# A change to a kernel

A Trainium2 kernel in Tile. Each change is traced through the code before it is run; then its result is given, and at the end why.

## The inputs

From the reference program:

~~~python
D_MODEL = 1024
BATCH = 1
SEQ = 256
DEPTH = 4
N_MIXERS = 4
N_HEADS = 8
HEAD_DIM = D_MODEL // N_HEADS
D_FF = 4 * D_MODEL
ROPE_THETA = 10000.0
NORM_EPS = 1e-6
NEG_INF = -1e30
NSA_KV_GROUPS = 2
NSA_HEADS_PER_GROUP = N_HEADS // NSA_KV_GROUPS
NSA_CMP_BLOCK = 32
NSA_CMP_STRIDE = 16
NSA_SEL_BLOCK = 64
NSA_SEL_TOPK = 16
NSA_WINDOW = 512
NSA_QBLOCK = 64
NSA_FORCE_BONUS = 1000.0
NSA_IN_DIM = N_HEADS * HEAD_DIM + 6 * NSA_KV_GROUPS * HEAD_DIM + 3 * N_HEADS
SB_QBLOCK = 128
CONV_WIDTH = 31
MOBA_BLOCK = 256
MOBA_TOPK = 3
MOBA_QBLOCK = 32
N_NSA = (DEPTH + 3) // 4
N_SB = (DEPTH + 2) // 4
N_CONV = (DEPTH + 1) // 4
N_MOBA = DEPTH // 4
kernel_name = 'hybrid_nsa_stickbreak_conformer_moba_trunk'
_drawn_inputs = setup_inputs
def setup_inputs(seed: int = 0) -> dict:
    key = jax.random.key(seed)
    keys = iter(jax.random.split(key, 32))
    def w(shape, fan_in):
        return jax.random.normal(next(keys), shape, jnp.float32) * (fan_in ** -0.5)
    def gain(shape):
        return 1.0 + 0.05 * jax.random.normal(next(keys), shape, jnp.float32)
    def small(shape, s):
        return s * jax.random.normal(next(keys), shape, jnp.float32)
    D, DH, L = D_MODEL, HEAD_DIM, NSA_CMP_BLOCK
    return {
        'x': jax.random.normal(next(keys), (BATCH, SEQ, D), jnp.float32),
        'attn_norm': gain((DEPTH, D)),
        'mlp_norm': gain((DEPTH, D)),
        'mlp_w_up': w((DEPTH, D, D_FF), D),
        'mlp_w_down': w((DEPTH, D_FF, D), D_FF),
        'nsa_w_in': w((N_NSA, D, NSA_IN_DIM), D),
        'nsa_q_norm': gain((N_NSA, DH)),
        'nsa_k_norm': gain((N_NSA, 3, DH)),
        'nsa_cmp_pos': small((N_NSA, 2, L, DH), 0.1),
        'nsa_w_cmp': w((N_NSA, 2, L, DH, DH), L * DH),
        'nsa_w_out': w((N_NSA, N_HEADS * DH, D), N_HEADS * DH),
        'sb_w_in': w((N_SB, D, 3 * N_HEADS * DH), D),
        'sb_w_out': w((N_SB, N_HEADS * DH, D), N_HEADS * DH),
        'conv_w_in': w((N_CONV, D, 2 * D), D),
        'conv_dw_w': w((N_CONV, CONV_WIDTH, D), CONV_WIDTH),
        'conv_dw_b': small((N_CONV, D), 0.02),
        'conv_ln_g': gain((N_CONV, D)),
        'conv_ln_b': small((N_CONV, D), 0.02),
        'conv_w_out': w((N_CONV, D, D), D),
        'moba_w_in': w((N_MOBA, D, 3 * N_HEADS * DH), D),
        'moba_q_norm': gain((N_MOBA, DH)),
        'moba_k_norm': gain((N_MOBA, DH)),
        'moba_w_out': w((N_MOBA, N_HEADS * DH, D), N_HEADS * DH),
    }
def setup_inputs(seed=0):
    import zlib
    import numpy as np
    out = dict(_drawn_inputs(seed))
    spreads = {}
    factors = {'nsa_q_norm': 3.948,
     'nsa_k_norm': 4.259,
     'conv_dw_b': 4.145,
     'conv_ln_g': 3.298,
     'conv_ln_b': 8.0,
     'moba_q_norm': 8.0,
     'moba_k_norm': 8.0}
    for name, (base, spread) in spreads.items():
        noise = np.random.default_rng([zlib.crc32(name.encode()), seed]).standard_normal(out[name].shape)
        drawn = base * np.exp(spread * noise) if base else spread * noise
        out[name] = __import__('jax').numpy.asarray(drawn.astype(out[name].dtype))
    for name, factor in factors.items():
        out[name] = (out[name] * factor).astype(out[name].dtype)
    return out
~~~

## The kernel

This version passes the check below. Parts that the changes do not touch are left out, as marked.

~~~python
import math
from contextlib import ExitStack
import numpy as np
import concourse.bass as bass
import concourse.tile as tile
from concourse import mybir
from concourse._compat import with_exitstack
F32 = mybir.dt.float32
F32R = mybir.dt.float32r
AF = mybir.ActivationFunctionType
ALU = mybir.AluOpType
AX = mybir.AxisListType
P = 128
S = 256
D = 1024
NT = S // P
KT = D // P
DFF = 4096
NH = 8
DH = 128
EPS = 1e-6
SCALE = DH ** -0.5
NEG = -1e30
CW = 31
NEG_SUM = -1e20
HU = 144
CONV_PLAN = (
# ... lines 28 to 30 left out
    (("stack", 3),),
    (("stack", 4), ("fetch", 0)),
    (("stack", 5), ("fetch", 1), ("pe", 0), ("taps", 4)),
    (("stack", 6), ("fetch", 2), ("pe", 1), ("taps", 5), ("pe", 2), ("taps", 6), ("split", 0)),
    (("stack", 7), ("fetch", 3), ("rows", 0), ("rows", 1), ("pe", 3), ("taps", 7), ("pe", 4), ("rows", 2), ("rows", 3),
     ("pe", 5), ("split", 1), ("pe", 6), ("rows", 4), ("rows", 5), ("pe", 7), ("rows", 6), ("rows", 7)),
)
FILL = 11
EARLY = 2
LATE = 8
STEPS = ((0, 1), (1, 1), (2, 2), (4, 2), (6, 2))
TURNS = (6,)
UNITS = ((4, 0), (4, 1)) + tuple((h, t) for t in range(2) for h in range(5, 8))
M1 = 3
LAG = 1
UPF = 2
FIRST = 4
NSA_CHUNKS = (
# ... lines 49 to 55 left out
NSA_BASE = {"q": 0, "kc": 1024, "vc": 1280, "ks": 1536, "vs": 1792, "kw": 2048, "vw": 2304, "gates": 2560}
# ... lines 57 to 59 left out
def trunk(ctx: ExitStack, tc: tile.TileContext, A: dict, out: bass.AP):
    nc = tc.nc
    const = ctx.enter_context(tc.tile_pool(name="const", bufs=1))
    rawp = ctx.enter_context(tc.tile_pool(name="rawp", bufs=3))
    hlp = ctx.enter_context(tc.tile_pool(name="hlp", bufs=8))
    act = ctx.enter_context(tc.tile_pool(name="act", bufs=2))
    sm = ctx.enter_context(tc.tile_pool(name="sm", bufs=4))
    ps = ctx.enter_context(tc.tile_pool(name="ps", bufs=2, space=bass.MemoryType.PSUM))
    def bank(tag, name):
        return ps.tile([P, 512], F32, tag=tag, bufs=4 if tag == "B" else 2, name=name)
    def start_norm(i):
        n = Norm()
        n.g = gains[:, i]
        n.xT = act.tile([P, KT, 2, NT, P], F32R, tag="aT", name="xT")
        n.s2 = act.tile([P, S], F32, tag="s2", name="s2")
        return n
    def split(hi, lo, src):
        a = nc.scalar.copy(hi, src)
        return a, nc.vector.tensor_sub(lo, src, hi.bitcast(F32))
    def prep(n, m):
        gain_split(n, m)
        squares(n, m)
    def gain_split(n, m):
        hi = n.xT[:, m, 0].rearrange("p t c -> p (t c)")
        lo = n.xT[:, m, 1].rearrange("p t c -> p (t c)")
        nc.scalar.mul(hi, xr[:, m], n.g[:, m:m + 1])
        nc.vector.scalar_tensor_tensor(lo, xr[:, m], n.g[:, m:m + 1], hi.bitcast(F32), op0=ALU.mult, op1=ALU.subtract)
    def squares(n, m):
        if m == 0:
            nc.scalar.activation(n.s2, xr[:, m], AF.Square)
        else:
            sq = act.tile([P, S], F32, tag="sq", name="sq")
            nc.scalar.activation(sq, xr[:, m], AF.Square)
            nc.vector.tensor_add(n.s2, n.s2, sq)
    def token_stats(n, tag):
        o = bank(tag, "ms")
        for t in range(NT):
            nc.tensor.matmul(o[:, 2 * t:2 * t + 2], lhsT=n.s2[:, t * P:(t + 1) * P], rhs=mean[:, 0:2], start=t == 0,
                             stop=t == NT - 1, skip_group_check=True)
        n.me = sm.tile([P, NT], F32, tag="nme", name="nme")
        nc.vector.tensor_scalar(n.me, o[:, 0:2 * NT].rearrange("p (t c) -> p t c", c=2)[:, :, 0], EPS, None,
                                op0=ALU.add)
    def finish(m, o, n):
        nc.vector.tensor_add(xr[:, m], xr[:, m], o)
        prep(n, m)
    def rstd(n):
        r = sm.tile([P, NT], F32, tag="rstd", name="rstd")
        nc.gpsimd.tensor_tensor(r, n.me, nhalf[:, :NT], op=ALU.pow)
        return [r[:, t:t + 1] for t in range(NT)]
    def broadcast_rows(dst, cols, tag):
        o = bank(tag, "bc")
        for t in range(NT):
            nc.tensor.matmul(o[:, t * P:(t + 1) * P], lhsT=cols[t].to_broadcast([P, P]), rhs=ident, start=t == 0,
                             stop=t == NT - 1, skip_group_check=True)
        if dst is None:
            return o
        nc.scalar.copy(dst, o[:, :S])
    def piece(src, n, parts, before=None, raw=None):
        w = n // parts
        loaded = raw is not None
        if not loaded:
            raw = rawp.tile([P, 2048], F32, tag="raw", name="raw")
        if before is None and not loaded:
            nc.sync.dma_start(raw[:, :n], src)
        got = []
        for i in range(parts):
            wh = hlp.tile([P, 1024], F32R, tag="wh", name="wh")
            wl = hlp.tile([P, 1024], F32R, tag="wl", name="wl")
            r = raw[:, i * w:(i + 1) * w]
            if before is None:
                nc.scalar.copy(wh[:, :w], r)
                nc.vector.tensor_sub(wl[:, :w], r, wh[:, :w].bitcast(F32))
            else:
                for k in range(2):
                    h = slice(k * w // 2, (k + 1) * w // 2)
                    go = before()
                    nc.sync.dma_start(r[:, h], src[:, i * w + h.start:i * w + h.stop])
                    go()
                    nc.scalar.copy(wh[:, h], r[:, h])
                    nc.vector.tensor_sub(wl[:, h], r[:, h], wh[:, h].bitcast(F32))
            got.append((wh, wl))
        return got
    def col_chunk(w, off, width, before=None, halves=(0, 1), raw=None):
        views = []
        for half in halves:
            n = 4 * width
            for wh, wl in piece(w[:, off + half * n:off + (half + 1) * n], n, 2, before, None if half else raw):
                for k in range(2):
                    views.append((wh[:, k * width:(k + 1) * width], wl[:, k * width:(k + 1) * width]))
        return views
    waiting = []
    def flush():
        while waiting:
            waiting.pop(0)()
    def mm3(o, aT, kt, t, w, first, last):
        wh, wl = w
        nc.tensor.matmul(o, lhsT=aT[:, kt, 0, t, :], rhs=wh, start=first, stop=False)
        nc.tensor.matmul(o, lhsT=aT[:, kt, 0, t, :], rhs=wl, start=False, stop=False)
        nc.tensor.matmul(o, lhsT=aT[:, kt, 1, t, :], rhs=wh, start=False, stop=last)
    def proj(aT, views, width, tags):
        os_ = [bank(tag, "proj") for tag in tags]
        for kt in range(KT):
            if kt in TURNS and waiting:
                waiting.pop(0)()
            for t in range(NT):
                mm3(os_[t][:, :width], aT, kt, t, views[kt], kt == 0, kt == KT - 1)
        return os_
    def proj_T(aT, v, fs):
        os_ = [bank("B", "projT") for f in fs]
        for kt in range(KT):
            for part, width in enumerate((2 * S, S)):
                rhs = aT[:, kt] if part == 0 else aT[:, kt, 0]
                for o, f in zip(os_, fs):
                    nc.tensor.matmul(o[:, :width], lhsT=v[kt][part][:, f * P:(f + 1) * P], rhs=rhs,
                                     start=kt == 0 and part == 0, stop=kt == KT - 1 and part == 1)
        return os_
    def mm3_T(o, w, aT, kt, first, last):
        wh, wl = w
        nc.tensor.matmul(o, lhsT=wh, rhs=aT[:, kt, 0], start=first, stop=False, skip_group_check=True)
        nc.tensor.matmul(o, lhsT=wh, rhs=aT[:, kt, 1], start=False, stop=False, skip_group_check=True)
        nc.tensor.matmul(o, lhsT=wl, rhs=aT[:, kt, 0], start=False, stop=last, skip_group_check=True)
    class Acc:
        def __init__(self):
            self.b = {}
        def add(self, m, w, aT, kt, first, last):
            if m // 2 not in self.b:
                self.b[m // 2] = bank("AC"[m // 4], f"acc{m // 2}")
            fs = slice(m * P, (m + 1) * P)
            mm3_T(self.tile(m), (w[0][:, fs], w[1][:, fs]), aT, kt, first and m % 2 == 0, last)
        def tile(self, m):
            return self.b[m // 2][:, (m % 2) * S:(m % 2 + 1) * S]
    class Out:
        def __init__(self, aT, w, n, early=4):
            self.aT, self.n = aT, n
            self.w, self.src, self.raws = [], w, {}
            self.acc = Acc()
            if early:
                self.load(range(early))
        def load(self, parts):
            for i in parts:
                self.w += piece(self.src[:, i * 2048:(i + 1) * 2048], 2048, 2, raw=self.raws.get(i))
        def fetch(self, i, eng):
            self.raws[i] = rawp.tile([P, 2048], F32, tag="raw", name="raw")
            eng.dma_start(self.raws[i], self.src[:, i * 2048:(i + 1) * 2048])
        def go(self, kts, ms):
            last = KT - 1 in kts
            pairs = [(m, kt) for m in ms for kt in kts] if last else [(m, kt) for kt in kts for m in ms]
            for m, kt in pairs:
                self.acc.add(m, self.w[kt], self.aT, kt, kt == 0, kt == KT - 1)
                if kt == KT - 1:
                    finish(m, self.acc.tile(m), self.n)
    def mlp(i, n, nxt_i, side=None, raw=None):
        with tc.tile_pool(name=f"mlp{i}", bufs=2) as mp:
# ... lines 213 to 217 left out
            rinv = sm.tile([P, NT], F32, tag="rinv", name="rinv")
            if final:
                xs = [mp.tile([P, D], F32, tag=f"xs{t}", bufs=1, name=f"xs{t}") for t in range(NT)]
            def stats():
                token_stats(n, "B")
                nc.vector.reciprocal(rinv, n.me)
                if final:
                    for t in range(NT):
                        for c in range(2):
                            pt = bank("B", "xt")
                            for k in range(4):
                                nc.tensor.transpose(pt[:, k * P:(k + 1) * P], xr[:, 4 * c + k, t * P:(t + 1) * P],
                                                    ident)
                            nc.scalar.copy(xs[t][:, c * 512:(c + 1) * 512], pt)
            def add(t, h):
                y = mp.tile([P, 512], F32, tag="y", name="y")
                moved = nc.scalar.mul(y, rows[t, h], rinv[:, t:t + 1])
                def go():
                    pt = bank("A", "yT")
                    for k in range(4):
                        nc.tensor.transpose(pt[:, k * P:(k + 1) * P], y[:, k * P:(k + 1) * P], ident)
                    x = xr[:, 4 * h:4 * h + 4, t * P:(t + 1) * P]
                    nc.vector.tensor_add(x, x, pt.rearrange("p (a b) -> p a b", b=P))
                    if t == NT - 1:
                        for k in range(4):
                            gain_split(nxt, 4 * h + k)
                waiting.append(go)
                return moved
            def up(j):
                v = col_chunk(A[f"up{i}"], j * 4096, 512, raw=None if j else raw)
                s = mp.tile([P, 4, S], F32, tag="s", name="s")
                os_ = []
                for f in range(4):
# ... lines 251 to 253 left out
                    b = mp.tile([P, S], F32, tag="b", name="b")
                    nc.scalar.copy(b, o[:, S:])
                    nc.vector.tensor_add(s[:, f], o[:, :S], b)
                q = mp.tile([P, 4, S], F32, tag="q", name="q")
                nc.vector.scalar_tensor_tensor(q, s, 0.0, s, op0=ALU.max, op1=ALU.mult)
                u = mp.tile([P, 4, 2, NT, P], F32R, tag="u", name="u")
# ... lines 260 to 300 left out
    def gain_tables(eng, G, tabs, gains, gsw, n):
        st = rawp.tile([P, 2048], F32, tag="raw", name="tabs")
        g = st[:, :2 * n * DH].rearrange("p (i n d) -> p i n d", i=2, n=n)
        for i, a in enumerate((gains, gsw)):
            nc.sync.dma_start(g[:, i], bass.AP(tensor=a.tensor, offset=a.offset, ap=[[0, P], [DH, n], [1, DH]]))
        cs = st[:, 1024:].rearrange("p (t q i d) -> p t q i d", t=NT, q=2, i=2)
        nc.sync.dma_start(cs, tabs)
        for t in range(NT):
            for i in range(2):
                eng.tensor_tensor(G[:, t, i, 0], g[:, i, 0], cs[:, t, 0, i], op=ALU.mult)
                eng.tensor_tensor(G[:, t, i, 1:], g[:, i, 1:],
                                        cs[:, t, 1, i][:, None, :].to_broadcast([P, n - 1, DH]), op=ALU.mult)
    def swapped(a, nh):
        return bass.AP(tensor=a.tensor, offset=a.offset + 64, ap=[a.ap[0], [DH, nh], [-64, 2], [1, 64]])
    def head_sum(pool, v, nh, me, ss):
        sq = pool.tile([P, 4, DH], F32, tag="t2", bufs=3, name="sq")
        nc.scalar.activation(sq[:, :nh], v, AF.Square)
        nc.vector.tensor_reduce(ss, sq[:, :nh], axis=AX.X, op=ALU.add)
        nc.vector.tensor_scalar(ss, ss, me, None, op0=ALU.add)
    def head_scale(pool, v, nh, me, dst):
        ss = sm.tile([P, 4], F32, tag="ss", name="ss")
        head_sum(pool, v, nh, me, ss[:, :nh])
        nc.gpsimd.tensor_tensor(dst, ss[:, :nh], nhalf[:, :nh], op=ALU.pow)
    def head_scales(pool, os_, nh, he, joint=True):
        ss = sm.tile([P, NT, 4], F32, tag="ss2", name="ss2")
        got = []
        for t in range(NT):
            head_sum(pool, os_[t][:, :nh * DH].rearrange("p (h d) -> p h d", d=DH), nh, he[t], ss[:, t, :nh])
            if not joint:
                r = sm.tile([P, 4], F32, tag="rs", name="rs")
                nc.gpsimd.tensor_tensor(r[:, :nh], ss[:, t, :nh], nhalf[:, :nh], op=ALU.pow)
                got.append(r)
        if joint:
            rs = sm.tile([P, NT, 4], F32, tag="rs8", name="rs8")
# ... lines 335 to 338 left out
    def rope(pool, src, nh, g1, g2, shape4=None):
        m1 = pool.tile([P, 4, DH], F32, tag="m1", bufs=M1, name="m1")
        m2 = pool.tile([P, 4, DH], F32, tag="t2", bufs=3, name="m2")
# ... lines 342 to 355 left out
    def normed(pool, src, nh, rs):
        v = src.rearrange("p (h d) -> p h d", d=DH)
        qn = pool.tile([P, 4 * DH], F32, tag="t2", bufs=3, name="qn")
        nc.vector.tensor_tensor(qn[:, :nh * DH].rearrange("p (h d) -> p h d", d=DH), v,
                                rs[:, :nh, None].to_broadcast([P, nh, DH]), op=ALU.mult)
        return qn[:, :nh * DH]
    def head_eps(n):
        got = []
        for t in range(NT):
            e = sm.tile([P, 1], F32, tag="heps", name="heps")
            nc.vector.tensor_scalar(e, n.me[:, t:t + 1], DH * EPS, None, op0=ALU.mult)
            got.append(e)
        return got
    def nsa(n, first):
        aT = n.xT
        nxt = start_norm(4)
        with tc.tile_pool(name="nsa", bufs=1) as sp:
            G = sp.tile([P, NT, 2, 4, DH], F32, name="G")
            mks = sp.tile([P, 256], F32, name="mks")
            mk = sp.tile([P, 256], F32R, name="mk")
            diag2 = mk[:, None, :P].to_broadcast([P, 2, P])
            posT = sp.tile([P, 2, 32], F32, name="posT")
            qT = sp.tile([P, NH, S], F32, name="qT")
            kcat = sp.tile([P, 2, 544], F32, name="kcat")
            vv = sp.tile([P, NT, 2, 2, DH], F32, name="vv")
            gates = sp.tile([P, NT, NH, 3], F32, name="gates")
            rq = sp.tile([P, NT, NH], F32, name="rq")
            nrq = sp.tile([P, NT, NH], F32, name="nrq")
            vcmp = sp.tile([P, DH], F32, name="vcmp")
            wcmp = [sp.tile([P, P], F32, name=f"wcmp{i}") for i in range(3)]
            quarters = sp.tile([P, 32], F32, name="quarters")
            oT = act.tile([P, KT, 2, NT, P], F32R, tag="aT", name="oT")
            with tc.tile_pool(name="nsw", bufs=2) as wp:
                he, rx, nrx = [], [], []
                def stats():
                    token_stats(n, "B")
                    he.extend(head_eps(n))
                    rx.extend(rstd(n))
                    for t in range(NT):
                        r_ = sm.tile([P, 1], F32, tag="nrx", name="nrx")
                        nc.vector.tensor_scalar(r_, rx[t], -1.0, None, op0=ALU.mult)
                        nrx.append(r_)
                def transpose_to(dsts, srcs):
                    def go():
                        pt = bank("B", "pt")
                        for i, s_ in enumerate(srcs):
                            nc.tensor.transpose(pt[:, i * P:(i + 1) * P], s_, ident)
                        for d_, (a, b) in dsts:
                            v = pt[:, a * P:b * P].rearrange("p (a b) -> p a b", b=P)
                            if len(d_.shape) == 4:
                                v = v.rearrange("p a (n r) -> p a n r", r=16)
                            nc.scalar.copy(d_, v)
                    waiting.append(go)
                def queries(t, src, h0, nh):
                    v = src.rearrange("p (h d) -> p h d", d=DH)
                    head_scale(wp, v, nh, he[t], rq[:, t, h0:h0 + nh])
                    r = rope(wp, src, nh, G[:, t, 0, 0:1].to_broadcast([P, nh, DH]),
                             G[:, t, 1, 0:1].to_broadcast([P, nh, DH]))
                    nc.vector.tensor_scalar(nrq[:, t, h0:h0 + nh], rq[:, t, h0:h0 + nh], -1.0, None, op0=ALU.mult)
                    transpose_to([(qT[:, h0:h0 + nh, t * P:(t + 1) * P], (0, nh))], [r[:, h] for h in range(nh)])
                kcT = wp.tile([P, 2, 16, 36], F32, tag="kcT", bufs=1, name="kcT")
# ... lines 417 to 420 left out
                def chunk(ci):
                    width = (offs[ci + 1] - offs[ci]) // 8
                    if ci == 0:
                        views = col_chunk(A["nsa_w"], 0, width, first)
                        for m in range(KT):
                            squares(n, m)
                        ahead.extend(col_chunk(A["nsa_w"], offs[1], width, None, (0,)))
                        gain_tables(nc.vector, G, A["rope"], A["nsa_gain"], A["nsa_gsw"], 4)
                    elif ci == 1:
                        views = ahead + col_chunk(A["nsa_w"], offs[1], width, None, (1,))
                    else:
                        views = col_chunk(A["nsa_w"], offs[ci], width)
                    os_ = proj(aT, views, width, "AC")
                    for t in range(NT):
                        o = os_[t]
                        ts_ = slice(t * P, (t + 1) * P)
                        if not he:
                            stats()
                        if t == 0 and ci < 2:
                            rs = head_scales(wp, os_, 2 + 2 * ci, he)
                        if ci == 0:
                            kn = normed(wp, o[:, :256], 2, rs[t])
                            r = rope(wp, kn, 2, G[:, t, 0, 1:2].to_broadcast([P, 2, DH]),
                                     G[:, t, 1, 1:2].to_broadcast([P, 2, DH]))
                            vc = wp.tile([P, 2, DH], F32, tag="vc", name="vc")
                            nc.scalar.mul(vc, o[:, 256:].rearrange("p (a b) -> p a b", b=P), rx[t])
                            cols = [kcT[:, kv, :, 1 + 16 * t:17 + 16 * t].rearrange("p r (n g) -> p g n r", g=2)
                                    for kv in range(2)]
                            transpose_to([(cols[0], (0, 2)), (cols[1], (2, 4))],
                                         [r[:, 0], r[:, 1], vc[:, 0], vc[:, 1]])
                        elif ci == 1:
                            kn = normed(wp, o, 4, rs[t])
                            g1, g2 = ([G[:, t, i, 2 + k:3 + k].to_broadcast([P, 2, DH]) for k in range(2)]
                                      for i in range(2))
                            r = rope(wp, kn, 4, g1, g2, True)
                            base = 288 * t
                            transpose_to([(kcat[:, :, base:base + P], (0, 2)),
                                          (kcat[:, :, base + P:base + 2 * P], (2, 4))], [r[:, h] for h in range(4)])
                        elif ci == 2:
                            queries(t, o, 0, 4)
                        elif ci == 5:
                            queries(t, o[:, :384], 5, 3)
                        else:
                            g = ci - 3
                            nc.scalar.mul(vv[:, t, :, g], o[:, :256].rearrange("p (a b) -> p a b", b=P), rx[t])
                            if ci == 3:
                                gt = gates[:, t].rearrange("p a b -> p (a b)")
                                nc.scalar.activation(gt, o[:, 256:280], AF.Exp, scale=nrx[t])
                                nc.vector.tensor_scalar(gt, gt, 1.0, None, op0=ALU.add)
                            else:
                                queries(t, o[:, 256:384], 4, 1)
                def tables():
                    nc.sync.dma_start(mks, A["nsa_mask"])
                    nc.vector.tensor_copy(mk, mks)
                    nc.gpsimd.tensor_copy(identr, ident)
                    nc.sync.dma_start(posT, A["nsa_pos"])
                    nc.sync.dma_start(quarters, A["cmp_sum"])
                    nc.gpsimd.memset(kcT[:, :, :, 34:36], 0.0)
                    for z in [vcmp] + wcmp:
                        nc.gpsimd.memset(z, 0.0)
                    nc.gpsimd.tensor_copy(kcT[:, :, :, 0:34:33], posT.rearrange("p k (a r) -> p k r a", a=2))
                def compress(kv):
                    pc = bank("B", "pc")
                    for hf in range(2):
                        raw = rawp.tile([P, 2048], F32, tag="raw", name="rawc")
                        nc.sync.dma_start(raw, A["nsa_cmp"][:, kv, hf * 2048:(hf + 1) * 2048])
                        for k in range(16):
                            r, a = divmod(k, 2)
                            j = 64 * a + 32 * (r % 2)
                            nc.tensor.matmul(pc[j:j + 32, :DH], lhsT=kcT[:, kv, 8 * hf + r, 3 * a:3 * a + 32],
                                             rhs=raw[:, k * DH:(k + 1) * DH], start=hf == 0 and r < 2,
                                             stop=hf == 1 and r >= 6, skip_group_check=True)
                    part = wp.tile([P, DH], F32, tag="part", name="part")
                    nc.scalar.copy(part, pc[:, :DH])
                    pt = bank("B", "pt")
                    if kv == 0:
                        nc.tensor.matmul(pt[:, :32], lhsT=part, rhs=quarters, start=True, stop=True)
                        for g in range(2):
                            nc.scalar.copy(kcat[:, g, 256:288], pt[:, :32])
                    else:
                        nc.tensor.matmul(pt[:32, :DH], lhsT=quarters, rhs=part, start=True, stop=True)
                        nc.scalar.copy(vcmp[:32], pt[:32, :DH])
                def scores(h, t):
# ... lines 504 to 507 left out
                    mx = sm.tile([P, 3], F32, tag="mx", name="mx")
                    if t == 0:
                        s0 = bank("B", "sc")
                        nc.tensor.matmul(s0[:, 256:288], lhsT=identr, rhs=mk[:, P + 32 * g:][:, :32],
                                         start=True, stop=False, skip_group_check=True)
                        nc.tensor.matmul(s0[:, :256], lhsT=identr, rhs=diag2, start=False, stop=False,
                                         skip_group_check=True)
                        nc.tensor.matmul(s0[:, :288], lhsT=q, rhs=kcat[:, g, :288], start=False, stop=True,
                                         skip_group_check=True)
                        nc.vector.tensor_reduce(mx[:, 0:2], s0[:, :256].rearrange("p (a b) -> p a b", b=P),
                                                axis=AX.X, op=ALU.max)
                        views = [s0[:, :P], s0[:, P:256], s0[:, 256:288]]
                    else:
                        kb = kcat[:, g]
                        views = []
                        for br in range(2):
                            s0 = bank("B", f"sc{br}")
                            nc.tensor.matmul(s0[:, P:256], lhsT=identr, rhs=mk[:, :P], start=True, stop=False,
                                             skip_group_check=True)
                            if br == 0:
                                nc.tensor.matmul(s0[:, 256:288], lhsT=identr, rhs=mk[:, P + 64 + 32 * g:][:, :32],
                                                 start=False, stop=False, skip_group_check=True)
                                nc.tensor.matmul(s0[:, 256:288], lhsT=q, rhs=kb[:, 256:288], start=False, stop=False,
                                                 skip_group_check=True)
                                cmp_view = s0[:, 256:288]
                            rhs = bass.AP(tensor=kb.tensor, offset=kb.offset + br * P,
                                          ap=[kb.ap[0], [288, 2], [1, P]])
                            nc.tensor.matmul(s0[:, :256], lhsT=q, rhs=rhs, start=False, stop=True,
                                             skip_group_check=True)
                            nc.vector.tensor_reduce(mx[:, br:br + 1], s0[:, :256], axis=AX.X, op=ALU.max)
                            views.append(s0[:, :256])
                        views.append(cmp_view)
                    nc.vector.tensor_reduce(mx[:, 2:3], views[2], axis=AX.X, op=ALU.max)
                    nm = sm.tile([P, 3], F32, tag="nm", name="nm")
                    nc.vector.tensor_scalar(nm, mx, NEG_SUM, nr, op0=ALU.max, op1=ALU.mult)
                    pr = wp.tile([P, 544], F32, tag="pr", bufs=4, name="pr")
                    sums = sm.tile([P, 3], F32, tag="sums", name="sums")
# ... lines 545 to 547 left out
                    co = sm.tile([P, 3], F32, tag="co", name="co")
# ... lines 549 to 555 left out
                def mix(h, t, pr):
                    g = h // 4
                    nb = 1 + t
                    w = nb * P
                    pp = bank("C", "pp")
                    for i in range(2 * nb):
                        nc.tensor.transpose(pp[:, i * P:(i + 1) * P], pr[:, i * P:(i + 1) * P], ident)
                    PT = wp.tile([P, 4, P], F32, tag="PT", bufs=3, name="PT")
                    nc.scalar.copy(PT[:, :2 * nb], pp[:, :2 * w].rearrange("p (a b) -> p a b", b=P))
                    po = bank("C", "po")
                    nc.tensor.transpose(po[:32, :P], pr[:, 2 * w:2 * w + 32], ident)
                    PTc = wcmp[0]
                    wcmp.append(wcmp.pop(0))
                    nc.scalar.copy(PTc[:32], po[:32, :P])
                    ov = po[:, P:256]
                    for k in range(2 * nb):
                        nc.tensor.matmul(ov, lhsT=vv[:, k % nb, k // nb, g], rhs=PT[:, k], start=k == 0, stop=False)
                    nc.tensor.matmul(ov, lhsT=vcmp, rhs=PTc, start=False, stop=True)
                    split(oT[:, h, 0, t], oT[:, h, 1, t], ov)
                def attend(units, first=None):
                    held = []
                    for i, (h, t) in enumerate(units):
                        if first and i in first:
                            first[i]()
                        held.append((h, t, scores(h, t)))
                        if i >= LAG:
                            mix(*held.pop(0))
                    for u in held:
                        mix(*u)
                chunk(0)
                tables()
                chunk(1)
                chunk(2)
                compress(0)
                chunk(3)
                flush()
                attend([(h, t) for t in range(NT) for h in range(4)], {1: lambda: compress(1)})
                chunk(4)
                chunk(5)
                attend(UNITS, {1: lambda: waiting.pop(0)(), 2: flush})
                o = Out(oT, A["nsa_wo"], nxt)
                o.go(range(4), range(4))
                o.go(range(4, 8), range(4))
                o.go(range(4), range(4, 8))
                o.go(range(4, 8), range(4, 8))
        return nxt
    def stick(n):
        aT = n.xT
        nxt = start_norm(5)
        with tc.tile_pool(name="sb", bufs=1) as sp, tc.tile_pool(name="sbw", bufs=2) as wp:
            mkr = sp.tile([P, P], F32R, name="mkr")
            tri = sp.tile([P, 2, P], F32R, name="tri")
            st = wp.tile([P, 384], F32, tag="e", bufs=3, name="st")
            nc.sync.dma_start(st, A["sb_tri"])
            nc.vector.tensor_copy(mkr, st[:, :P])
            nc.vector.tensor_copy(tri, st[:, P:].rearrange("p (a b) -> p a b", b=P))
            qT = sp.tile([P, NH, S], F32, name="qT")
            kT = sp.tile([P, NH, S], F32, name="kT")
            vv = sp.tile([P, NT, D], F32, name="vv")
            rbc = sp.tile([P, S], F32, name="rbc")
            rx = []
            def stats():
                token_stats(n, "C")
                rx.extend(rstd(n))
                broadcast_rows(rbc, rx, "C")
            oT = act.tile([P, KT, 2, NT, P], F32R, tag="aT", name="oT")
            def heads_T(col, dst, h0, scale):
# ... lines 623 to 625 left out
                for f in range(4):
# ... lines 627 to 631 left out
                    b = wp.tile([P, S], F32, tag="b", name="b")
                    nc.scalar.copy(b, o[:, S:])
                    nc.vector.tensor_add(b, o[:, :S], b)
                    nc.vector.scalar_tensor_tensor(dst[:, h0 + f], b, scale, rbc, op0=ALU.mult, op1=ALU.mult)
            def values(col, hf):
                v = col_chunk(A["sb_w"], col * 4096, 512)
                os_ = proj(aT, v, 512, "AC")
                for t in range(NT):
                    nc.scalar.mul(vv[:, t, hf * 512:(hf + 1) * 512], os_[t], rx[t])
            def logits(h):
                z = bank("B", "z")[:, :384]
                nc.tensor.matmul(z[:, :S], lhsT=identr, rhs=mkr[:, None, :].to_broadcast([P, 2, P]), start=True,
                                 stop=False, skip_group_check=True)
                nc.tensor.matmul(z[:, P:], lhsT=kT[:, h, :P], rhs=qT[:, h], start=False, stop=False,
                                 skip_group_check=True)
                nc.tensor.matmul(z[:, :P], lhsT=kT[:, h, P:], rhs=qT[:, h, P:], start=False, stop=True,
                                 skip_group_check=True)
                e = wp.tile([P, 384], F32, tag="e", bufs=3, name="e")
                nc.scalar.activation(e, z, AF.Abs)
                nc.scalar.activation(e, e, AF.Exp, scale=-1.0)
                nc.scalar.activation(e, e, AF.Ln, bias=1.0)
                s_ = wp.tile([P, 384], F32, tag="sp", bufs=2, name="sp_")
                nc.vector.scalar_tensor_tensor(s_, z, 0.0, e, op0=ALU.max, op1=ALU.add)
                parts = wp.tile([P, 2, 384], F32R, tag="parts", bufs=4, name="parts")
# ... lines 656 to 658 left out
            def weights(z, parts):
                for i in range(2):
                    nc.tensor.matmul(z, lhsT=tri[:, 0], rhs=parts[:, i], start=False, stop=False,
                                     skip_group_check=True)
                    nc.tensor.matmul(z[:, S:], lhsT=tri[:, 1], rhs=parts[:, i, :P], start=False, stop=i == 1,
                                     skip_group_check=True)
                a = wp.tile([P, 384], F32, tag="a", bufs=4, name="a")
                nc.scalar.activation(a, z, AF.Exp)
                return a
            def mix(h, a):
                ov = bank("B", "ov")
                hs = slice(h * DH, (h + 1) * DH)
                nc.tensor.matmul(ov[:, :S], lhsT=vv[:, 0, hs], rhs=a[:, P:], start=True, stop=False)
                nc.tensor.matmul(ov[:, P:S], lhsT=vv[:, 1, hs], rhs=a[:, :P], start=False, stop=True)
                split(oT[:, h, 0], oT[:, h, 1], ov[:, :S].rearrange("p (t c) -> p t c", c=P))
# ... lines 674 to 691 left out
    def taps_tile(ch):
        w = tapp.tile([P, 8, 4, 32], F32, tag="taps", bufs=4, name="taps")
        nc.vector.tensor_tensor(w.rearrange("p g m (e q) -> p (g m e) q", q=16),
                                eye[:, None, :].to_broadcast([P, 64, 16]),
                                tp[:, ch, :, None].to_broadcast([P, 64, 16]), op=ALU.mult)
        taps[ch] = w
    def conv(n):
        aT = n.xT
        nxt = start_norm(6)
        with tc.tile_pool(name="cv", bufs=1) as sp, tc.tile_pool(name="cvw", bufs=2) as wp, \
                tc.tile_pool(name="cvd", bufs=2, space=bass.MemoryType.DRAM) as dp:
            cw = sp.tile([P, KT, 4], F32, name="cw")
            nc.sync.dma_start(cw, A["conv_small"])
            up = sp.tile([P, KT, 2, HU], F32, name="upad")
            nc.vector.memset(up[:, :, :, :15], 0.0)
            nc.vector.memset(up[:, :, :, 15 + P:], 0.0)
            us = sp.tile([P, KT, S], F32, name="us")
            st6 = sp.tile([P, KT, 6], F32, name="st6")
            mv = sp.tile([P, NT, 2], F32, name="mv")
            rbc = sp.tile([P, S], F32, name="rbc")
            oT = act.tile([P, KT, 2, NT, P], F32R, tag="aT", name="oT")
            ust, uc = {}, {}
            def stack(ch):
                dr = dp.tile([2, P, HU], F32, tag="dr", name="dr")
                last[:1] = [nc.scalar.dma_start(dr.rearrange("e p y -> p e y"), up[:, ch])]
                n = 8 * HU - 4
                st = wp.tile([P, 8 * HU], F32, tag="st", bufs=5, name="st")
                for e in range(2):
                    last[3] = nc.gpsimd.dma_start(st[64 * e:64 * e + 64, :n],
                                                  bass.AP(tensor=dr.tensor, offset=dr.offset + e * P * HU,
                                                          ap=[[8 * HU, 16], [1, 4], [1, n]]))
                ust[ch] = st
            def on_pe(ch):
                st = ust.pop(ch)
                o = bank("B", "cv")
                for h in range(2):
                    for m in range(4):
                        for c in range(4):
                            x = (4 * h + c) * HU + 4 * m
                            nc.tensor.matmul(o[32 * c:32 * c + 32, h * P:(h + 1) * P], lhsT=taps[ch][:, 4 * h + c, m],
                                             rhs=st[:, x:x + P], start=m == 0, stop=m == 3, skip_group_check=True)
                uc[ch] = wp.tile([P, 2, P], F32, tag="uc", bufs=3, name="uc")
                last[2] = nc.vector.tensor_tensor(uc[ch], o[:, :S].rearrange("p (h j) -> p h j", h=2),
                                        cw[:, ch, 0:2, None].to_broadcast([P, 2, P]), op=ALU.add)
            def by_token(ch):
                u = uc.pop(ch)
                pt = bank("AC"[ch % 2], "uT")
                for h in range(2):
                    nc.tensor.transpose(pt[:, h * P:(h + 1) * P], u[:, h], ident)
                nc.vector.bn_stats(st6[:, ch], pt[:, :S].rearrange("p (g e q) -> p g q e", e=2, q=16))
                nc.scalar.copy(us[:, ch], pt[:, :S])
# ... lines 743 to 745 left out
            def split_out(i):
                with tc.issue_after(last[1].ins), tc.issue_after(last[2].ins):
                    outs[0].load([i])
            def fetch(i):
                k = 0 if i < 3 else 3
                with tc.issue_after(last[k].ins):
                    outs[0].fetch(i, nc.gpsimd if k else nc.scalar)
            def run(work):
                for kind, what in work:
                    {"stack": stack, "pe": on_pe, "rows": by_token, "fetch": fetch, "split": split_out,
                 "taps": taps_tile}[kind](what)
            def gate(ch, o):
                ab = wp.tile([P, 2, S], F32, tag="ab", name="ab")
                nc.vector.tensor_tensor(ab, o.rearrange("p (a b) -> p a b", a=2),
                                        rbc[:, None, :].to_broadcast([P, 2, S]), op=ALU.mult)
                last[1] = nc.scalar.activation(ab[:, 1], ab[:, 1], AF.Sigmoid)
                a, b = (ab[:, i].rearrange("p (j e) -> p e j", e=2) for i in range(2))
                last[2] = nc.vector.tensor_mul(up[:, ch, :, 15:15 + P], a, b)
                run(CONV_PLAN[ch])
# ... lines 765 to 770 left out
                def products(f, kts):
                    for i in range(2):
                        fs = slice((2 * i + f) * P, (2 * i + f + 1) * P)
                        for kt in kts:
                            for m, (wi, xi) in enumerate(((0, 0), (0, 1), (1, 0))):
                                nc.tensor.matmul(os_[f][:, i * S:(i + 1) * S], lhsT=v[kt][wi][:, fs],
                                                 rhs=aT[:, kt, xi], start=kt == 0 and m == 0 and i == 0,
                                                 stop=kt == KT - 1 and m == 2, skip_group_check=True)
# ... lines 779 to 795 left out
            rs = sm.tile([P, NT], F32, tag="rstd", name="rs")
# ... lines 797 to 801 left out
            for c0, w in STEPS:
                h = slice(c0, c0 + w)
                un = wp.tile([P, 2, NT, P], F32, tag="ab", name="un")
# ... lines 805 to 809 left out
                ac = wp.tile([P, 2, S], F32, tag="ac", name="ac")
# ... lines 811 to 823 left out
            raw = rawp.tile([P, 2048], F32, tag="raw", name="raw")
# ... lines 825 to 829 left out
    def moba(n):
        aT = n.xT
        nxt = start_norm(7)
        with tc.tile_pool(name="mb", bufs=1) as sp:
            G = sp.tile([P, NT, 2, 2, DH], F32, name="G")
            qT = sp.tile([P, NH, S], F32, name="qT")
            kT = sp.tile([P, NH, S], F32, name="kT")
            vv = sp.tile([P, NT, D], F32, name="vv")
            mkr = sp.tile([P, P], F32R, name="mkr")
            rq = sp.tile([P, NT, NH], F32, name="rq")
            oT = act.tile([P, KT, 2, NT, P], F32R, tag="aT", name="oT")
            with tc.tile_pool(name="mbw", bufs=2) as wp:
                st = wp.tile([P, 384], F32, tag="p2", bufs=4, name="st")
                he, rx = [], []
                def stats():
                    token_stats(n, "B")
                    he.extend(head_eps(n))
                    rx.extend(rstd(n))
                def heads(col, dst, h0, ty):
# ... lines 849 to 854 left out
                    for t in range(NT):
# ... lines 856 to 867 left out
                        def go(r=r, t=t):
                            pt = bank("B", "pt")
                            for h in range(4):
                                nc.tensor.transpose(pt[:, h * P:(h + 1) * P], r[:, h], ident)
                            nc.scalar.copy(dst[:, h0:h0 + 4, t * P:(t + 1) * P], pt.rearrange("p (a b) -> p a b", b=P))
                        waiting.append(go)
                def values(col, hf):
                    v = col_chunk(A["moba_w"], col * 4096, 512)
                    os_ = proj(aT, v, 512, "AC")
                    for t in range(NT):
                        nc.scalar.mul(vv[:, t, hf * 512:(hf + 1) * 512], os_[t], rx[t])
                def weights(h):
                    sc = bank("B", "sc")
                    nc.tensor.matmul(sc[:, P:384], lhsT=identr, rhs=mkr[:, None, :].to_broadcast([P, 2, P]), start=True,
                                     stop=False, skip_group_check=True)
                    nc.tensor.matmul(sc[:, :S], lhsT=qT[:, h, P:], rhs=kT[:, h], start=False, stop=False,
                                     skip_group_check=True)
                    nc.tensor.matmul(sc[:, S:384], lhsT=qT[:, h, :P], rhs=kT[:, h, :P], start=False, stop=True,
                                     skip_group_check=True)
                    nm = sm.tile([P, 2], F32, tag="nm", name="nm")
                    parts = ((1, slice(0, S)), (0, slice(S, 384)))
                    for t, sl in parts:
                        nc.vector.tensor_reduce(nm[:, t:t + 1], sc[:, sl], axis=AX.X, op=ALU.max)
                    nc.vector.scalar_tensor_tensor(nm, nm, -1.0, rq[:, :, h], op0=ALU.mult, op1=ALU.mult)
                    p = wp.tile([P, 384], F32, tag="p2", bufs=4, name="p")
                    sums = sm.tile([P, 2], F32, tag="sums", name="sums")
# ... lines 894 to 900 left out
                def turned(p):
                    pp = bank("B", "pp")
                    for i, c in enumerate((S, 0, P)):
                        nc.tensor.transpose(pp[:, i * P:(i + 1) * P], p[:, c:c + P], ident)
                    pT = wp.tile([P, 384], F32, tag="pT", bufs=4, name="pT")
                    nc.scalar.copy(pT, pp[:, :384])
                    return pT
                def mix(h, pT):
                    ov = bank("B", "ov")
                    hs = slice(h * DH, (h + 1) * DH)
                    nc.tensor.matmul(ov[:, :S], lhsT=vv[:, 0, hs], rhs=pT[:, :S], start=True, stop=False)
                    nc.tensor.matmul(ov[:, P:S], lhsT=vv[:, 1, hs], rhs=pT[:, S:], start=False, stop=True)
                    split(oT[:, h, 0], oT[:, h, 1], ov[:, :S].rearrange("p (t c) -> p t c", c=P))
                heads(0, kT, 0, 1)
                heads(1, qT, 0, 0)
                values(2, 0)
                flush()
                p = [weights(h) for h in range(4)]
                heads(3, kT, 4, 1)
                pT = [turned(x) for x in p]
                heads(4, qT, 4, 0)
                for h in range(4):
                    mix(h, pT[h])
                flush()
                p = [weights(h) for h in range(4, 8)]
                values(5, 1)
                o = Out(oT, A["moba_wo"], nxt)
                pT = []
                for kt in range(4):
                    o.go([kt], range(8))
                    pT.append(turned(p[kt]))
                for h in range(4):
                    mix(4 + h, pT[h])
                o.go(range(4, 8), range(8))
        return nxt
    xr = const.tile([P, KT, S], F32, name="xr")
    gains = const.tile([P, 8, KT], F32, name="gains")
    ident = const.tile([P, P], F32, name="ident")
    nc.scalar.dma_start(gains, A["norms"])
    nc.scalar.dma_start(ident, A["ident"])
    nhalf = const.tile([P, 4], F32, name="nhalf")
    nc.vector.memset(nhalf, -0.5)
    mean = const.tile([P, P], F32, name="mean")
    nc.vector.memset(mean, 1.0 / D)
    n = start_norm(0)
    feats = list(range(KT))
    def load_x():
        m = feats.pop(0)
        if m < 2 or m % 2 == 0:
            ms = slice(m, m + (1 if m < 2 else 2))
            nc.sync.dma_start(xr[:, ms], A["x"][:, ms])
        return lambda: gain_split(n, m)
    o = bank("C", "warm")
    for _ in range(10):
        nc.tensor.matmul(o[:, :P], lhsT=mean, rhs=mean, start=True, stop=True)
    identr = const.tile([P, P], F32R, name="identr")
    n = nsa(n, load_x)
    n = mlp(0, n, 1)
    n = stick(n)
    taps = {}
    with tc.tile_pool(name="taps", bufs=1) as tapp:
        tp = tapp.tile([P, KT, 64], F32, name="tp")
        nc.sync.dma_start(tp, A["conv_taps"])
        eye = tapp.tile([P, 16], F32, name="eye")
        nc.sync.dma_start(eye, A["eye16"])
        n = mlp(1, n, 2, lambda j: taps_tile(j) if j < 4 else None)
        n, raw = conv(n)
    n = mlp(2, n, 3, None, raw)
    n = moba(n)
    mlp(3, n, None)
def _chunks(w, cols):
    out = []
    for c in cols:
        a = np.concatenate([w[:, i:j] for i, j in c], axis=1)
        out.append(a.reshape(KT, P, -1).transpose(1, 0, 2).reshape(P, -1))
    return np.ascontiguousarray(np.concatenate(out, axis=1))
def _even(n, width=512):
    return [[(i, i + width)] for i in range(0, n, width)]
def _constants():
# ... lines 980 to 1005 left out
    return {
        "cmp_sum": quarters.reshape(P, 32),
        "ident": np.eye(P, dtype=np.float32), "rope": rope, "causal": causal,
        "nsa_mask": np.ascontiguousarray(mask.astype(np.float32)), "sb_tri": tri.astype(np.float32),
    }
def _layout(x):
# ... lines 1012 to 1026 left out
    a["nsa_wo"] = _chunks(f["nsa_w_out"][0], _even(D, D))
    swap = lambda g: np.concatenate([g[:, 64:], g[:, :64]], axis=1)
    g = np.concatenate([f["nsa_q_norm"], f["nsa_k_norm"][0]], axis=0)
    a["nsa_gain"], a["nsa_gsw"] = g, swap(g)
    g = np.concatenate([f["moba_q_norm"], f["moba_k_norm"]], axis=0)
    a["moba_gain"], a["moba_gsw"] = g, swap(g)
    a["nsa_pos"] = np.ascontiguousarray(f["nsa_cmp_pos"][0].transpose(2, 0, 1))
    a["nsa_cmp"] = np.ascontiguousarray(
        f["nsa_w_cmp"][0].reshape(2, 2, 16, DH, DH).transpose(3, 0, 2, 1, 4).reshape(P, 2, -1))
    thirds = [[(b + 512 * h, b + 512 * h + 512)] for h in range(2) for b in (0, 1024, 2048)]
# ... lines 1037 to 1051 left out
    a["eye16"] = np.tile(np.repeat(np.eye(16, dtype=np.float32), 4, axis=0), (2, 1))
# ... lines 1053 to 1056 left out
def kernel(**inputs):
# ... lines 1058 to 1061 left out
    aps = {k[3:]: nc.dram_tensor(k, v.shape, mybir.dt.from_np(v.dtype), kind="ExternalInput").ap()
           for k, v in arrays.items()}
    out = nc.dram_tensor("out", (S, D), F32, kind="ExternalOutput").ap()
# ... lines 1065 to 1071 left out
~~~

## The check

Each version is built for the chip and then run in the instruction-level simulator with its race detector on. The run must end, and the outputs must be finite and agree with the reference within bounds. A version can fail by a data race, a semaphore race, a deadlock, NaN or inf, wrong values, a read of memory that it has not written, or a refusal by the build. The simulator fills memory that was never written with NaN and refuses most reads of bytes that still belong to an earlier tile. Tile gives a tile its slot at its first write; tiles of one tag take their slots in the order in which the code first writes them, while other ready work may be reordered; a deadlock over slots is found when the kernel is built.

## Change 1, to the kernel above

~~~diff
--- before.py
+++ after.py
@@ -39,7 +39,7 @@
 EARLY = 2
 LATE = 8
 STEPS = ((0, 1), (1, 1), (2, 2), (4, 2), (6, 2))
-TURNS = (6,)
+TURNS = (3, 6)
 UNITS = ((4, 0), (4, 1)) + tuple((h, t) for t in range(2) for h in range(5, 8))
 M1 = 3
 LAG = 1
@@ -479,17 +479,21 @@
                     for z in [vcmp] + wcmp:
                         nc.gpsimd.memset(z, 0.0)
                     nc.gpsimd.tensor_copy(kcT[:, :, :, 0:34:33], posT.rearrange("p k (a r) -> p k r a", a=2))
+                held = nxt.xT.rearrange("p k s t c -> p (k s t c)").bitcast(F32)
+                def fetch(kv):
+                    for hf in range(2):
+                        h = slice(hf * 2048, (hf + 1) * 2048)
+                        nc.sync.dma_start(held[:, h], A["nsa_cmp"][:, kv, h])
                 def compress(kv):
                     pc = bank("B", "pc")
                     for hf in range(2):
-                        raw = rawp.tile([P, 2048], F32, tag="raw", name="rawc")
-                        nc.sync.dma_start(raw, A["nsa_cmp"][:, kv, hf * 2048:(hf + 1) * 2048])
                         for k in range(16):
                             r, a = divmod(k, 2)
                             j = 64 * a + 32 * (r % 2)
                             nc.tensor.matmul(pc[j:j + 32, :DH], lhsT=kcT[:, kv, 8 * hf + r, 3 * a:3 * a + 32],
-                                             rhs=raw[:, k * DH:(k + 1) * DH], start=hf == 0 and r < 2,
-                                             stop=hf == 1 and r >= 6, skip_group_check=True)
+                                             rhs=held[:, (16 * hf + k) * DH:(16 * hf + k + 1) * DH],
+                                             start=hf == 0 and r < 2, stop=hf == 1 and r >= 6,
+                                             skip_group_check=True)
                     part = wp.tile([P, DH], F32, tag="part", name="part")
                     nc.scalar.copy(part, pc[:, :DH])
                     pt = bank("B", "pt")
@@ -585,11 +589,14 @@
                 chunk(0)
                 tables()
                 chunk(1)
+                fetch(0)
                 chunk(2)
                 compress(0)
+                fetch(1)
+                compress(1)
                 chunk(3)
                 flush()
-                attend([(h, t) for t in range(NT) for h in range(4)], {1: lambda: compress(1)})
+                attend([(h, t) for t in range(NT) for h in range(4)])
                 chunk(4)
                 chunk(5)
                 attend(UNITS, {1: lambda: waiting.pop(0)(), 2: flush})
~~~

### Trace

1. The diff in order.
 - `TURNS = (3, 6)`: `proj` pops `waiting` at kt 3 and at kt 6, where it popped only at kt 6.
 - `held = nxt.xT...bitcast(F32)`: a flat F32 view of the `act` tile of tag "aT" made by `start_norm(4)`.
 - `fetch(kv)`: two DMAs on nc.sync into `held`, 2048 columns each.
 - `compress`: the `rawp` tile and its DMA go. The matmul's `rhs` becomes `held[:, (16 * hf + k) * DH:...]`.
 - Call order: `fetch(0)` after `chunk(1)`, and `compress(0)`, `fetch(1)`, `compress(1)` after `chunk(2)`. The first `attend` loses its callback at index 1.

2. `TURNS`. `chunk(0)` appends two closures, one per t. `chunk(1)` pops both, at kt 3 and 6, then appends two. `chunk(2)` pops those and appends two from `queries`. `chunk(3)` pops both and appends none, because `ci == 3` only scales `vv` and forms `gates`. The following `flush()` finds an empty list. `chunk(4)` appends two through `queries(t, ..., 4, 1)`, `chunk(5)` pops them and appends two. In the second `attend`, index 1 runs `waiting.pop(0)()` with two present, and index 2 flushes the last. Does unit (5, 0) at index 2 find its `qT`? `first[i]()` precedes `scores`, so yes. Units (4, 0) and (4, 1) at indices 0 and 1 use the closures popped in `chunk(5)`. No pop meets an empty list.

3. Does an early pop read a source too early or lack a bank? The closures read `r` and `vc`, written before `waiting.append(go)`, and take a "B" bank while `proj` holds A and C. Four "B" slots exist, and the closure needs nothing from the open `proj` groups. In `moba` the closures also use "B". Whether `mlp`'s lines leave closures of `add` (bank "A") for `proj` is left out and is not decided here.

4. Size and indexing of `held`. `nxt.xT` is [P, 8, 2, 2, 128], 4096 elements per partition. `fetch` writes 0:2048 and 2048:4096. In `compress`, hf=0 k=0 reads 0:128, hf=0 k=15 reads 1920:2048, hf=1 k=15 reads (31)*128 = 3968:4096. The old code read `raw[:, k * DH:...]` of a piece starting at hf*2048, the same weights. Bounds and values agree.

5. Operand rules. The view is F32, 4-byte data in SBUF, written by DMA and read as the moving operand of a matmul with an F32 `lhsT`, as `raw` was. As to values, the later `gain_split` overwrites every element before `mlp` reads it. The bytes `compress` reads are written by `fetch(kv)` under the same tile. `fetch(1)` overwrites what `compress(0)` reads; both accesses are of one tile, so the tracked WAR dependency makes the DMA wait for the matmuls.

6. `compress(0)` needs `kcT` with kv=0: the border from `tables()` and the columns from both closures of `chunk(0)`, which ran during `chunk(1)`. `compress(1)` needs the same columns, with kv=1. Both results, `kcat[:, g, 256:288]` and `vcmp[:32]`, are written before the first `scores` and `mix` in code order. The removed callback takes no needed write with it.

7. Slots of tag "aT". The pool is `act`, `bufs=2`, with no override on any of the tiles. Three are involved: `n.xT`, `nxt.xT` and `oT`. In the version before the change the first writes came in the order `n.xT` (`gain_split` in `chunk(0)`), `oT` (the first `mix`), `nxt.xT` (`finish` in `Out.go`). The third could take the slot of `n.xT`, whose last reads are in `chunk(5)`. What is the order now? `fetch(0)` writes `nxt.xT` after `chunk(1)`. So `n.xT` has slot 0, `nxt.xT` has slot 1, and `oT` is third.

8. When does a slot free for `oT`? `nxt.xT` is still written by `finish` -> `prep` -> `gain_split`, after `o.go`, which itself reads `oT`; slot 1 cannot free before `oT` exists. `n.xT` is read by `os_ = proj(aT, views, width, "AC")` in `chunk(4)` and `chunk(5)`. So `oT` can only follow the last matmuls of `chunk(5)`.

9. Can `chunk(4)` and `chunk(5)` run ahead of the first `attend`'s writes to `oT`? The engines' ready work may be reordered, so this needs a resource that binds them. `proj` takes one "A" bank and one "C" bank. Tag "C" has 2 slots. Each `mix` takes `pp = bank("C", "pp")` and then `po = bank("C", "po")`, and `po` is released only after `split(oT[:, h, 0, t], oT[:, h, 1, t], ov)`, with `ov = po[:, P:256]`. The first `attend` has 8 units, hence 16 "C" tiles, all first written before the "C" bank of `chunk(4)`.

10. By hand. Mix 0: `pp` is copied to `PT` and freed; `po` fills, and its `split` waits for an `oT` slot. Mix 1: `pp` takes the other C slot and is copied and freed; `po` takes it and waits as well. Mix 2: `pp` finds both C slots held by `po` of mix 0 and of mix 1. `chunk(4)`'s "C" bank is behind mix 2 to 7 in the tag's order. So `chunk(4)` never completes its t = 1 projection, `n.xT` is never released, `oT` gets no slot, and the two `po` banks never free. The cycle closes.

11. Does anything open the cycle? `n.xT` has no shorter lifetime, since `aT = n.xT` is the operand of every `chunk`. The "C" tag has no third buffer: `bufs=4 if tag == "B" else 2`. No reordering helps, as first writes of one tag follow the code. If the code order is followed plainly, `oT`'s first write precedes `chunk(4)` and stops directly.

12. Weighing. The indices, weights, pops and data dependencies of the new `compress` hold. The slot demand does not: three "aT" tiles must be live over two slots between the first `mix` and `chunk(5)`, and the C banks tie the release to the waiting writer. This is certain on every schedule and is met before any simulation of values. The forecast is a deadlock over slots, found at the build.

Verdict before the run: it deadlocks (chance of passing: 3 in 100).

### Result

The version deadlocked.

~~~text
DeadlockException: Deadlock detected!
Tile wh_1498 (needed by I-1500, InstTensorCopy from kernel.py::130) is waiting for a slot of tag 'wh' (without tag= or offset=, a tile's tag is its name) of pool 'hlp' (bufs=8); all of that tag's slots are held by wh_1000, wh_1004, wh_1010, wh_1014, wh_1096, wh_1100, wh_1106, wh_1110.
Tile oT_117 (needed by I-755, InstTensorCopy from kernel.py::77) is waiting for a slot of tag 'aT' of pool 'act' (bufs=2); all of that tag's slots are held by xT_83, xT_97.
Tile raw_1526 (needed by I-1527, InstDMACopy from kernel.py::123) is waiting for a slot of tag 'raw' (without tag= or offset=, a tile's tag is its name) of pool 'rawp' (bufs=3); all of that tag's slots are held by raw_1496, raw_1506, raw_1516.
Tile pp_808 (needed by I-809, InstMatmult from kernel.py::566) is waiting for a slot of tag 'C' of pool 'ps' (bufs=2); all of that tag's slots are held by po_749, po_781.
Tile pr_913 (needed by I-915, InstActivation from kernel.py::550) is waiting for a slot of tag 'pr' (without tag= or offset=, a tile's tag is its name) of pool 'nsw' (bufs=4); all of that tag's slots are held by pr_766, pr_798, pr_835, pr_872.
Tile pt_1134 (needed by I-1135, InstMatmult from kernel.py::402) is waiting for a slot of tag 'B' of pool 'ps' (bufs=4); all of that tag's slots are held by sc0_900, sc0_941, sc1_906, sc1_947.
If the tiles on a line above must be live at the same time, raise bufs= for their tag or give some of them another tag.
  line 1074, in kernel: with tile.TileContext(nc) as tc:
~~~

## Why change 1 failed

Another version passed the same check. Against the failing version (the hunks that bear on the fault; 5 others are left out):

~~~diff
--- before.py
+++ after.py
@@ -479,21 +481,19 @@
                     for z in [vcmp] + wcmp:
                         nc.gpsimd.memset(z, 0.0)
                     nc.gpsimd.tensor_copy(kcT[:, :, :, 0:34:33], posT.rearrange("p k (a r) -> p k r a", a=2))
-                held = nxt.xT.rearrange("p k s t c -> p (k s t c)").bitcast(F32)
-                def fetch(kv):
-                    for hf in range(2):
-                        h = slice(hf * 2048, (hf + 1) * 2048)
-                        nc.sync.dma_start(held[:, h], A["nsa_cmp"][:, kv, h])
                 def compress(kv):
                     pc = bank("B", "pc")
                     for hf in range(2):
+                        raw = rawp.tile([P, 2048], F32, tag="raw", name="rawc")
+                        nc.sync.dma_start(raw, A["nsa_cmp"][:, kv, hf * 2048:(hf + 1) * 2048])
                         for k in range(16):
                             r, a = divmod(k, 2)
                             j = 64 * a + 32 * (r % 2)
                             nc.tensor.matmul(pc[j:j + 32, :DH], lhsT=kcT[:, kv, 8 * hf + r, 3 * a:3 * a + 32],
-                                             rhs=held[:, (16 * hf + k) * DH:(16 * hf + k + 1) * DH],
-                                             start=hf == 0 and r < 2, stop=hf == 1 and r >= 6,
-                                             skip_group_check=True)
+                                             rhs=raw[:, k * DH:(k + 1) * DH], start=hf == 0 and r < 2,
+                                             stop=hf == 1 and r >= 6, skip_group_check=True)
+                    if kv == 0:
+                        flush()
                     part = wp.tile([P, DH], F32, tag="part", name="part")
                     nc.scalar.copy(part, pc[:, :DH])
                     pt = bank("B", "pt")
@@ -589,14 +589,10 @@
                 chunk(0)
                 tables()
                 chunk(1)
-                fetch(0)
                 chunk(2)
+                chunk(3)
                 compress(0)
-                fetch(1)
-                compress(1)
-                chunk(3)
-                flush()
-                attend([(h, t) for t in range(NT) for h in range(4)])
+                attend([(h, t) for t in range(NT) for h in range(4)], {1: lambda: compress(1)})
                 chunk(4)
                 chunk(5)
                 attend(UNITS, {1: lambda: waiting.pop(0)(), 2: flush})
~~~

The change lets `fetch(0)` write the weights into `nxt.xT` through `held`. Tile gives a slot at the first write, so the pool `act`, tag "aT", `bufs=2`, is then held by `n.xT` and `nxt.xT`: "held by xT_83, xT_97". The first `split(oT[:, h, 0, t], ...)` needs a third slot, the message's `oT_117`, needed by I-755. `nxt.xT` stays live because `finish` writes it after `Out.go` has read `oT`. `n.xT` stays live until `proj(aT, ...)` in `chunk(4)` and `chunk(5)`. Those follow eight `mix` calls, whose "C" banks fill up: `po_749` and `po_781` wait for their `split`, `pp_808` waits for a bank, and `chunk(4)`'s C bank stands behind it. The lines on `pr`, `B`, `wh` and `raw` are likely consequences.

In the kernel before the change the order of first writes was `n.xT`, `oT`, `nxt.xT`, and the last one came after `chunk(5)`, when `n.xT` was free. The repair deletes `held` and `fetch`, and reads through `rawp` again. That cures the fault, since `nxt.xT` again gets its first write in `finish`. The deciding rule, a slot at first write and first writes of one tag in code order, comes from the stated checker rules; the message names the holders.

On a chip. The build stops while the instructions are being ordered, so no program exists and nothing reaches a chip.

The trace in hindsight. The forecast was right. Steps 7 to 10 decided it: `fetch(0)` moves the first write of `nxt.xT` ahead of `oT`, two "aT" slots are taken, and the hand run of the C banks ends with the two `po` tiles held and the `pp` of mix 2 waiting. The message shows the same, with `po_749`, `po_781` and `pp_808`. The recount gives 8 units and 16 C tiles in the first `attend`, and columns 3968:4096 for the last read of `held`. The result settles the doubt of step 9, whether `chunk(4)` could run ahead and release `n.xT`: it could not. The correctness of the `held` reads and of the pops at kt 3 was not run. Step 3 left the closures of `mlp` open, because those lines are left out.

To carry over. When a change borrows a rotating tile as scratch before its usual first write, list the tiles of its tag in the new order of first writes, and check that each later one can get a slot without waiting for work that itself waits on that tile.
